# A change to a kernel

A Trainium2 kernel in raw Bass. Each change is traced through the code before it is run; then its result is given, and at the end why.

## The inputs

From the reference program:

~~~python
D_MODEL = 1024
BATCH = 1
SEQ = 256
DEPTH = 2
MEM_LEN = 256
EPS = 1e-6
RW_HEAD = 64
RW_HEADS = D_MODEL // RW_HEAD
RW_DECAY_LORA = 64
RW_AAA_LORA = 64
RW_MV_LORA = 32
RW_GN_EPS = 64e-5
GDN_HEAD = 128
GDN_HEADS = D_MODEL // GDN_HEAD
GDN_CONV = 4
GDN_CHUNK = 64
MLA_HEADS = 8
MLA_HEAD = D_MODEL // MLA_HEADS
MLA_Q_RANK = 256
MLA_KV_RANK = 256
IDX_HEADS = 8
IDX_HEAD = 64
TOPK_MAX = 256
Q_BLOCK = 128
XA_HEADS = 4
XA_HEAD = D_MODEL // XA_HEADS
D_FF = 2816
N_EXPERTS = 8
TOP_K = 2
D_FF_EXPERT = 3584
N_DENSE = (DEPTH + 1) // 2
N_MOE = DEPTH // 2
A_SPLITS = (D_MODEL, D_MODEL, D_MODEL, RW_DECAY_LORA, RW_AAA_LORA)
B_SPLITS = (3 * D_MODEL, GDN_HEADS, GDN_HEADS)
C_SPLITS = (MLA_Q_RANK, MLA_KV_RANK, IDX_HEAD, IDX_HEADS)
A_IN = sum(A_SPLITS)
B_IN = sum(B_SPLITS)
C_IN = sum(C_SPLITS)
G_IN = 3 * D_MODEL
D_IN = A_IN + B_IN + C_IN + G_IN
kernel_name = 'hybrid_rwkv7_gdn_dsa_moe_block'
~~~

The reference program's inputs, by name, type and shape:

~~~text
x: float32 [1, 256, 1024]
mem: float32 [1, 256, 1024]
norm_mix: float32 [2, 1024]
w_in: float32 [2, 1024, 9944]
rw_mu: float32 [2, 3200]
rw_w0: float32 [2, 1024]
rw_w2: float32 [2, 64, 1024]
rw_a0: float32 [2, 1024]
rw_a2: float32 [2, 64, 1024]
rw_k_k: float32 [2, 1024]
rw_k_a: float32 [2, 1024]
rw_r_k: float32 [2, 16, 64]
rw_gn_g: float32 [2, 1024]
rw_gn_b: float32 [2, 1024]
rw_v0: float32 [1, 1024]
rw_v1: float32 [1, 1024, 32]
rw_v2: float32 [1, 32, 1024]
gdn_conv: float32 [2, 4, 3072]
gdn_A_log: float32 [2, 8]
gdn_dt_bias: float32 [2, 8]
gdn_norm_g: float32 [2, 128]
mla_q_norm: float32 [2, 256]
mla_w_uq: float32 [2, 256, 1024]
mla_kv_norm: float32 [2, 256]
mla_w_uk: float32 [2, 256, 8, 128]
mla_w_uv: float32 [2, 256, 8, 128]
idx_w_q: float32 [2, 256, 512]
idx_k_g: float32 [2, 64]
idx_k_b: float32 [2, 64]
w_mix_out: float32 [2, 1024, 1024]
mem_norm: float32 [1024]
norm_xattn: float32 [2, 1024]
xa_w_q: float32 [2, 1024, 1024]
xa_w_kv: float32 [2, 1024, 2048]
xa_w_o: float32 [2, 1024, 1024]
norm_ffn: float32 [2, 1024]
ffn_w_gate: float32 [1, 1024, 2816]
ffn_w_up: float32 [1, 1024, 2816]
ffn_w_down: float32 [1, 2816, 1024]
moe_router: float32 [1, 1024, 8]
moe_w_gate: float32 [1, 8, 1024, 3584]
moe_w_up: float32 [1, 8, 1024, 3584]
moe_w_down: float32 [1, 8, 3584, 1024]
final_norm: float32 [1024]
~~~

## The kernel

This version passes the check below. Parts that the changes do not touch are left out, as marked.

~~~python
import itertools
import math
from contextlib import ExitStack
import numpy as np
import concourse.bass as bass
from concourse import mybir
F32 = mybir.dt.float32
ALU = mybir.AluOpType
ACT = mybir.ActivationFunctionType
AX = mybir.AxisListType
P = 128
D = 1024
T = 256
LAYERS = 2
KT = D // P
# ... lines 16 to 25 left out
NE = 8
# ... lines 27 to 34 left out
LEAST = 96
# ... lines 36 to 48 left out
CONSTS = [("ident", 128), ("ones", 128), ("blk", 128), ("maskbd", 128), ("antibd", 128),
# ... lines 50 to 55 left out
def make_consts():
# ... lines 57 to 59 left out
    same = (s // 64 == t // 64)
    strict, incl = sm < tm, sm <= tm
    c = {
        "ident": s == t, "ones": np.ones((P, P)), "blk": same, "maskbd": same, "antibd": ~same,
        "maskGA": np.where(t < 64, strict, incl), "maskGB": np.where(t < 64, incl, strict),
# ... lines 65 to 75 left out
SEMS = ("in_dma par_dma mem_dma wl_dma slot0 slot1 slot2 slot3 slot4 slot5 weights_used "
# ... lines 77 to 85 left out
        "w_hi w_lo wb_used f_hi act_f ffn_full silu act_t f_lo rt_full rt_d rt_e "
        "mo_xT mo_tok mo_m mo_A mo_yb mo_g0 mo_xg mo_used mo_act mo_tr mo_ah mo_al "
        "mo_gat mo_GA mo_gtr mo_GT mo_y mo_sc mo_x").split()
class Counter:
# ... lines 90 to 93 left out
    def inc(self, name):
        self.sent[name] = self.sent.get(name, 0) + 1
        self.latest = name
        return self.sems[name], 1
    def last(self):
        return self.sems[self.latest], self._at(self.latest, self.sent[self.latest])
    def need(self, name, k=1, spare=0, view=None):
        n = self.seen[name, view] = self.seen.get((name, view), 0) + k
        return self._at(name, n - spare) if n > spare else None
    def skip(self, name, k, view=None):
        self.seen[name, view] = self.seen.get((name, view), 0) + k
# ... lines 105 to 107 left out
        per = self.loop[1]
# ... lines 109 to 113 left out
def build(nc, x, mem, consts, params, w_in, w2, a2, v1, v2, w_uq, w_uk, w_uv, w_qI, w_mix, xa_q, xa_kv, xa_o,
          ff_g, ff_u, ff_d, router, me_g, me_u, me_d, final_norm, v_first, out):
    ctx = ExitStack()
    with ctx:
        def sb(name, shape):
            return ctx.enter_context(nc.sbuf_tensor(name, shape, F32))
        S = {n: ctx.enter_context(nc.semaphore(n)) for n in SEMS}
        bank = [ctx.enter_context(nc.psum_tensor(f"bank{i}", [P, 512], F32)) for i in range(8)]
        xt = sb("xt", [P, TT, D])
        feat = sb("feat", [P, KT, T])
# ... lines 124 to 128 left out
        gates = sb("gates", [P, TT, NE])
        rout = sb("rout", [P, KT, NE])
        rtmp = sb("rtmp", [P, 64])
# ... lines 132 to 136 left out
        at = 0
        def view(buf, start, *shape):
            v = buf[:, start:start + math.prod(shape)]
            names = "abcd"[:len(shape)]
            if len(shape) > 1:
                v = v.rearrange(f"p ({' '.join(names)}) -> p {' '.join(names)}", **dict(zip(names, shape)))
            return v
        def area(*shape):
            nonlocal at
            v = view(arena, at, *shape)
# ... lines 147 to 149 left out
        yflat = yacc[:, :, :].rearrange("p a b -> p (a b)")
        xn = view(arena, NORM_AT, TT, D)
        sqj = view(arena, NORM_AT + TT * D, D)
        rkv = area(24, T)
        qkv = view(ring, MIX_SLOTS * SLOT, 27, TAPS)
# ... lines 155 to 162 left out
        vfirst = view(arena, vf_at, KT, T)
# ... lines 164 to 170 left out
        X1, BK, VV = view(yflat, 0, 4, P), view(yflat, 512, 8, P), view(yflat, 1536, 4, P)
        RW_INV = [(Ym1, Wl[:, 0:2]), (X1, Wl[:, 2:4])]
        at = BASE
        gt = area(10, T)
        g8, b8, ab = rkv[:, 16], rkv[:, 17], rkv[:, 18:22]
        gbt = view(arena, 22 * T, TT, 16)
# ... lines 177 to 186 left out
        gVU, gW = area(2, 4, P), view(arena, ab_at, 4, T)
# ... lines 188 to 196 left out
        gt_b = view(arena, inv_at, 10, T)
        kq_b, dec_b = view(arena, ab_at, TT, 2, P), view(arena, ab_at + 512, TT, P)
# ... lines 199 to 209 left out
        at = KT * T
        kf = area(KT, T)
        cqk, kI = rkv[:, 18:22], rkv[:, 23]
        wI = view(rtmp, 0, TT, 8)
        at = BASE + 1040 + 1024
# ... lines 215 to 224 left out
        at = NORM_AT + TT * D + D
        kf_x, vt_x = area(KT, T), area(TT, D)
        at = 0
        def parts(*shape):
            a = area(math.prod(shape)).bitcast(mybir.dt.bfloat16)
            return [view(a, i * math.prod(shape), *shape) for i in range(2)]
# ... lines 231 to 235 left out
        BF16 = mybir.dt.bfloat16
        at = NORM_AT + TT * D + D
        xtok = view(area(2 * D).bitcast(BF16), 0, 2, TT, D)
        pick = view(area(TT * T).bitcast(BF16), 0, 2, TT, T)
        ident_b = area(P // 2).bitcast(BF16)
        gpick, GT = area(TT, T), area(TT, T)
# ... lines 242 to 247 stand in the diff
        def C(name, a=0, b=None):
            lo, w = CCOL[name]
            return cs[:, lo + a:lo + (w if b is None else b)]
        def pc(l, name, j=0):
            return par[:, l, PCOL[name] + j:PCOL[name] + j + 1]
        def b4(ap, n=4):
            return ap.unsqueeze(1).to_broadcast([ap.shape[0], n, ap.shape[1]])
        def bk(i, lo=0, w=512):
            return bank[i][:, lo:lo + w]
# ... lines 257 to 260 left out
        def beside(main, side, per=1, turns=None):
# ... lines 262 to 280 left out
        def woven(main, other, side, n, ahead=lambda k: True, skip=0):
            for k, _ in enumerate(main):
                if ahead(k):
                    fill(side, n)
                if k >= skip:
# ... lines 286 to 300 left out
        def both(main, other, side, n, late=False):
# ... lines 302 to 380 left out
        def side_round(n, point):
            e, f = n // STEPS, n % STEPS
            kind, r = SIDE.get((f, point), (None, 0))
            if kind == "g":
                return (kind, e + 1, r) if e < NE - 1 else (None, 0, 0)
# ... lines 386 to 388 left out
        def view_of(shape):
            return lambda b: view(ring, b * FFN_SLOT, *shape)
        class Stream:
            def __init__(self):
                self.n, self.last, self.count = 0, {}, [0] * MIX_SLOTS
# ... lines 394 to 424 left out
        def side_banks(l):
# ... lines 426 to 430 left out
            for n, units in enumerate(tiles):
                k = next(k for k, e in enumerate(ends) if starts[n] < e)
                b = 3 if free[k] and banks and banks[-1][0] == 7 and starts[n + 1] <= ends[k] else 7
                banks.append((b, last.get(b)))
# ... lines 435 to 438 left out
        def _(sp):
# ... lines 440 to 467 left out
            for l in range(LAYERS):
# ... lines 469 to 471 left out
                for i, ch in enumerate(mix_chunks(l)):
# ... lines 473 to 475 left out
                    if not l and i == MIX_SLOTS:
                        sp.dma_start(rout[:, :, :], rows(router)).then_inc(S["rout_dma"], 16)
# ... lines 478 to 486 left out
                if l == 0:
                    for ch in ffn_chunks(ff_g[0], ff_u[0], ff_d[0], FF):
                        b = ring_free(0, base)
                        for _, shape, src, _, _ in ch:
                            sp.dma_start(view(ring, b * FFN_SLOT, *shape), src).then_inc(S[f"slot{b}"], 16)
# ... lines 492 to 510 left out
        def _(pe):
# ... lines 512 to 514 left out
            mm, tr_ = nc.tensor.matmul, nc.tensor.transpose
            def tr(o, i_):
                return tr_(o, i_, C("ident")[0:i_.shape[0], 0:i_.shape[0]])
# ... lines 518 to 526 left out
            def unread(n, b):
                for _ in range(n):
                    mm(bk(b), C("ident"), C("cumask"), start=True, stop=True)
# ... lines 530 to 724 left out
            def front_rw(cp):
# ... lines 726 to 752 left out
                mm(bk(6), C("blk"), tw(4), start=True, stop=True).then_inc(S["rw_nrm"], 1)
# ... lines 754 to 756 left out
                mm(bk(0), C("blk"), tw(5), start=True, stop=True).then_inc(S["rw_sums"], 1)
# ... lines 758 to 772 left out
            def rwkv(l):
# ... lines 774 to 827 left out
                for i in range(4):
                    mm(bk(GN_BANK[i]), C("blk"), branch[:, 2 * i:2 * i + 2, :], start=True, stop=True).then_inc(S["gn_m"], 1)
                fill(side, 4)
                for i in range(4):
                    pe.wait_ge(S["gn_sq"], c.need("gn_sq"))
                    mm(bk(GN_BANK[i]), C("blk"), tmp[:, 2 * i:2 * i + 2, :], start=True, stop=True).then_inc(S["gn_v"], 1)
# ... lines 834 to 883 left out
            def front_gd(heads, bufs):
                gt, kq, dec, (b_bc, b_ss, b_kk, b_tr) = bufs
                for h in heads:
# ... lines 887 to 890 left out
                    mm(bk(b_ss), C("ones"), gt[:, 0:2, :], start=True, stop=True).then_inc(S["gd_ss"], 1)
# ... lines 892 to 930 left out
            def head_norm(pairs):
                for i in range(pairs):
                    yield
                    pe.wait_ge(S["gt_sq"], c.need("gt_sq"))
                    mm(bk(2), C("ones"), gt[:, 0:2, :], start=True, stop=True).then_inc(S["gt_ss"], 1)
# ... lines 936 to 970 left out
            def attention(heads, kt, kf, vt, side=None):
# ... lines 972 to 981 left out
                for h in range(heads):
# ... lines 983 to 985 left out
                    for s in range(TT):
                        for qt in range(TT):
                            m = tr(bk(4 + h % 2, 256 * s + P * qt, P), Pr[:, h % 2, qt * 256 + s * P:qt * 256 + (s + 1) * P])
# ... lines 989 to 1005 left out
            def cross(kf, vt):
# ... lines 1007 to 1014 left out
                def turned(h):
                    pe.wait_ge(S["at_p"], c.need("at_p"))
                    for s in range(TT):
                        for qt in range(TT):
                            m = tr(bk(4 + h % 2, 256 * s + P * qt, P), Pr[:, h % 2, qt * 256 + s * P:qt * 256 + (s + 1) * P])
# ... lines 1020 to 1035 left out
            def mla(l, keys):
                pe.wait_ge(S["ml_sq"], c.need("ml_sq"))
                for i in range(4):
                    m = mm(bk(2, 256 * (i // 2), T), C("ones"), mt[:, i, :], start=i % 2 == 0, stop=i % 2 == 1)
# ... lines 1040 to 1043 left out
                mm(bk(3, 0, T), C("blk"), kI, start=True, stop=True).then_inc(S["kI_m"], 1)
                fill(keys, 2)
                pe.wait_ge(S["kI_v"], c.need("kI_v"))
                mm(bk(3, T, T), C("blk"), mt[:, 4, :], start=True, stop=True).then_inc(S["kI_var"], 1)
                for _ in keys:
                    pass
                unread(4, 4)
# ... lines 1051 to 1071 left out
                proj_chunks(4, feat)
                attention(8, 1, kf, vt, values_beside())
            def to_residual(src, merging=False):
# ... lines 1075 to 1088 left out
                c.skip("x_new", 4)
            def xattn(l):
                proj_chunks(4, feat)
# ... lines 1092 to 1096 left out
            def weights_of(*shape):
# ... lines 1098 to 1100 left out
                return [view(w_parts[b][i], 0, *shape) for i in range(2)]
            def ffn(steps):
                for f in range(steps):
                    wg = weights_of(KT, 2 * P)
                    wu = weights_of(KT, 2 * P)
                    for j in range(2):
                        b = ngu[0] % 4
                        ngu[0] += 1
                        due = c.need("act_t", 1, spare=4, view="bank")
# ... lines 1110 to 1139 left out
                c.skip("x_new", 4)
            nact = [0]
            bufs_owed = [0]
            def gather(e, r, o):
                part, k0 = r // 4, 2 * (r % 4)
                for k in range(2):
                    for t in range(TT):
                        m = mm(bk(o, k * T, T), xtok[:, part, t, (k0 + k) * P:(k0 + k + 1) * P], pick[:, e % 2, t, :],
                               start=t == 0, stop=t == 1)
# ... lines 1149 to 1159 stand in the diff
                    for t in range(TT):
                        o = bank[4 + 2 * part + t][:, :].bitcast(BF16)
# ... lines 1162 to 1175 stand in the diff
                for r in range(8):
                    gather(0, r, r)
# ... lines 1178 to 1184 stand in the diff
                    pe.wait_ge(S["w_lo"], nff[0])
                    return [view(w_parts[b][i], 0, *shape) for i in range(2)]
                def up(n, phase):
                    e = n // STEPS
                    w = part_of(4, FE_STEP), part_of(4, FE_STEP)
                    for p in range(2):
# ... lines 1191 to 1222 left out
                def turned(e, r, o):
                    pe.wait_ge(S["mo_y"], 4 * (e + 1))
                    for d in range(4):
                        m = tr(bk(o, d * P, P), yT[:, 4 * (r % 2) + d, (r // 2) * P:(r // 2 + 1) * P])
                    m.then_inc(S["mo_tr"], 1)
                def weights_of_slots(e, o):
                    pe.wait_ge(S["mo_GA"], e + 1)
                    for s in range(TT):
                        for t in range(TT):
                            m = tr(bk(o, s * T + t * P, P), gpick[:, t, s * P:(s + 1) * P])
# ... lines 1233 to 1259 left out
                for n in range(NE * STEPS):
                    if n % STEPS == 0:
                        e = n // STEPS
                        pe.move_shape([width[e % 2]], [[(1, counts[e])]])
                        pe.wait_ge(S["mo_gat"], 8 * (e + 1))
                    up(n, 0)
                    side(n, 0)
                    up(n, 2)
                    side(n, 1)
                    if n:
                        down(n - 1, 0)
# ... lines 1271 to 1276 stand in the diff
                down(last, 1)
                for r in range(4):
                    pe.wait_ge(S["mo_act"], 2 * last + 2)
                    turned(NE - 1, r, (0, 1, 2, 3)[r])
                for r in range(4):
                    scatter(NE - 1, r, 4 + r % 3)
                    if r == 2:
                        pe.wait_ge(S["mo_x"], 4 * (NE - 1) + 1)
            pe.wait_ge(S["par_dma"], c.need("par_dma", 32))
            for l in range(LAYERS):
# ... lines 1287 to 1295 left out
                if l == 0:
                    unread(2, 3)
# ... lines 1298 to 1302 left out
        def _(pool):
# ... lines 1304 to 1314 left out
            def scaled(l, h):
# ... lines 1316 to 1322 left out
                nc.gpsimd.tensor_tensor(gAT[:, h], gAT[:, h], b4(C("gdnmask", P, 2 * P), 2), ALU.mult).then_inc(S["gd_pool"], 1)
# ... lines 1324 to 1328 left out
            for q in range(2 * NE * STEPS):
# ... lines 1330 to 1334 left out
        def _(act):
# ... lines 1336 to 1341 left out
            def norm_scale(src, final=False, x_new=(0, 0)):
# ... lines 1343 to 1355 left out
                sc.activation(xn[:, 0, :], src[:, 0, :], ACT.Copy, scale=small[:, 6:7]).then_inc(*c.inc("norm_x0"))
            def norm_gain(gain, l, dst):
                for k in range(KT // 2):
# ... lines 1359 to 1361 left out
                    sc.activation(dst[:, k, :], bk(4 + k // 2, (k % 2) * 256, T), ACT.Copy, scale=pc(l, gain, k)).then_inc(*c.inc("feat_ready"))
                c.skip("norm_T", 2)
            nproj = [0]
            def side_evac(dst, src, **kw):
                act.wait_ge(S["proj_full"], c.need("proj_full"))
                act.wait_ge(*c.last())
                sc.activation(dst, src, ACT.Copy, **kw).then_inc(*c.inc("proj_evac"))
            def evac(dst, f=ACT.Copy, **kw):
# ... lines 1370 to 1375 left out
            def inverted(sets, corners=False):
                if corners:
                    for i in range(len(sets)):
                        act.wait_ge(S["inv_V"], c.need("inv_V"))
                        act.wait_ge(*c.last())
                        sc.activation(gB[64:P, i, 0], bk4(4 + i)[64:P, :, 0:64], ACT.Copy).then_inc(*c.inc("inv_VU"))
                for b in range(LEVELS):
                    for i, (nt, xt_, vu, w) in enumerate(sets):
                        straight, crossed = inv_halves(i)
                        act.wait_ge(S["inv_V"], c.need("inv_V"))
                        sc.activation(vu[:, 0:2], straight, ACT.Copy).then_inc(*c.inc("act_step"))
                        sc.activation(vu[HALF[0], 2:4], crossed[HALF[1]], ACT.Copy).then_inc(*c.inc("inv_VU"))
# ... lines 1388 to 1390 left out
                for i, (nt, xt_, vu, w) in enumerate(sets):
                    act.wait_ge(S["inv_V"], c.need("inv_V"))
                    straight, crossed = inv_halves(i)
                    for h, p_ in enumerate(HALF):
                        sc.activation(xt_[p_, 0:2, p_], straight[p_, :, 64:P], ACT.Copy).then_inc(*c.inc("act_step"))
                    for h, p_ in enumerate(HALF):
                        sc.activation(xt_[p_, 2:4, p_], crossed[HALF[1 - h], :, 64:P], ACT.Copy).then_inc(*c.inc("inv_XT" if h else "act_step"))
                yield 1
                if corners:
                    for i in range(len(sets)):
                        act.wait_ge(S["inv_V"], c.need("inv_V"))
                        act.wait_ge(*c.last())
                        sc.activation(gB[0:64, i, 1], bk(4 + i, 0, T)[0:64].rearrange("p (a b) -> p a b", a=4), ACT.Copy).then_inc(*c.inc("inv_VU"))
# ... lines 1404 to 1417 left out
            def gdn_beside(l):
# ... lines 1419 to 1427 left out
                for h in range(2):
                    sc.activation(qkv[0:8, 25 + h, 3:3 + T], bk(banks[24], h * T, T)[32 * h:32 * h + 8], ACT.Copy).then_inc(*c.inc("proj_evac" if h else "act_step"))
# ... lines 1430 to 1435 left out
            def front_rw(l, cp):
                def values(p):
                    j = 2 * cp + p
                    act.wait_ge(*c.last())
                    sc.activation(VV[0:64, :, 64:128], rkv[0:64, 16 + j, :].rearrange("p (a b) -> p a b", a=4), ACT.Copy).then_inc(*c.inc("act_step"))
                    act.wait_ge(*c.last())
                    sc.activation(VV[64:128, :, 0:64], rkv[64:128, 16 + j, :].rearrange("p (a b) -> p a b", a=4), ACT.Copy).then_inc(*c.inc("rw_vv"))
                def turned(dst):
                    act.wait_ge(S["rw_tr"], c.need("rw_tr"))
                    act.wait_ge(*c.last())
                    sc.activation(dst, bk4(6), ACT.Copy).then_inc(*c.inc("rw_tm"))
# ... lines 1447 to 1490 left out
            def recur_rw(g):
                for q in range(RW_CHUNKS):
# ... lines 1493 to 1495 left out
                    sc.activation(branch[:, 4 * g:4 * g + 4, 64 * q:64 * q + 64], bk(5, 0, T).rearrange("p (a b) -> p a b", a=4), ACT.Copy).then_inc(*c.inc("rc_Of"))
                    yield
            def rwkv(l):
# ... lines 1499 to 1511 left out
                if l:
                    act.wait_ge(S["vlow_full"], c.need("vlow_full"))
                    act.wait_ge(*c.last())
                    sc.activation(vlo[0:32, :], bk(2, 0, T)[0:32], ACT.Copy).then_inc(*c.inc("vlow"))
# ... lines 1516 to 1581 left out
            def front_gd(l, heads, bufs):
                gt, kq, dec, (b_bc, b_ss, b_kk, b_tr) = bufs
                for h in heads:
# ... lines 1585 to 1605 left out
                    sc.activation(ktm[:, h, :], bk(b_tr, 0, P), ACT.Copy, scale=small[:, 32 + h:33 + h]).then_inc(*c.inc("act_step"))
                    act.wait_ge(*c.last())
                    sc.activation(vtm[:, h].rearrange("p a b -> p (a b)"), bk(b_tr, P, T), ACT.Copy).then_inc(*c.inc("gd_tm"))
                    yield
            def recur_gd(g):
                for t in range(TT):
# ... lines 1612 to 1616 left out
                    sc.activation(branch[:, 4 * g:4 * g + 4, t * P:(t + 1) * P], bk4(6), ACT.Copy).then_inc(*c.inc("gr_Of"))
# ... lines 1618 to 1663 left out
            def attention(heads, kt, masked, side=None):
# ... lines 1665 to 1672 left out
                for h in range(heads):
# ... lines 1674 to 1677 left out
                    sc.activation(PT[:, h % 2, :], bk(4 + h % 2), ACT.Copy).then_inc(*c.inc("at_PT"))
                    for d in range(kt):
# ... lines 1680 to 1682 left out
                        sc.activation(branch[:, j, :], bk(6 + j % 2, 0, T), ACT.Copy).then_inc(*c.inc("at_Of"))
# ... lines 1684 to 1687 left out
            def cross():
# ... lines 1689 to 1696 left out
                for h in range(4):
                    act.wait_ge(S["at_T"], c.need("at_T"))
                    act.wait_ge(*c.last())
                    sc.activation(PT[:, h % 2, :], bk(4 + h % 2), ACT.Copy).then_inc(*c.inc("at_PT"))
                    if h < 2:
                        weights(h + 2)
                    for j in (2 * h, 2 * h + 1):
                        act.wait_ge(S["at_O"], c.need("at_O"))
                        act.wait_ge(*c.last())
                        sc.activation(branch[:, j, :], bk(6 + j % 2, 0, T), ACT.Copy).then_inc(*c.inc("at_Of"))
# ... lines 1707 to 1743 left out
            def high_part():
# ... lines 1745 to 1751 left out
                sc.activation(w_parts[b][0], ring[:, b * FFN_SLOT:(b + 1) * FFN_SLOT], ACT.Copy).then_inc(*c.inc("w_hi"))
# ... lines 1753 to 1763 left out
            def moe():
                made = [2]
                def hi():
# ... lines 1767 to 1772 left out
                    sc.activation(w_parts[b][0], ring[:, b * FFN_SLOT:(b + 1) * FFN_SLOT], ACT.Copy).then_inc(S["w_hi"], 1)
                def gathered(e, r, o=7):
                    act.wait_ge(S["mo_g0"], 8 * e + r + 1)
                    k0 = 2 * (r % 4)
                    sc.activation(xg[:, e % 2, r // 4, k0:k0 + 2, :], bk(o).rearrange("p (a b) -> p a b", a=2), ACT.Copy).then_inc(S["mo_gat"], 1)
# ... lines 1778 to 1783 left out
                def hidden_hi(q):
# ... lines 1785 to 1787 left out
                    sc.activation(act_parts[0][:, 2 * (q % 4):2 * (q % 4) + 2, :], sil[:, q % 4], ACT.Copy).then_inc(S["mo_ah"], 1)
                def outputs(e):
                    act.wait_ge(S["mo_used"], used(STEPS * (e + 1), 5 if e < NE - 1 else 1))
                    if e:
                        act.wait_ge(S["mo_yb"], 4 * e)
                    for b in range(4):
                        sc.activation(yT[:, 2 * b:2 * b + 2, :], bk(3 + b).rearrange("p (a b) -> p a b", a=2), ACT.Copy).then_inc(S["mo_y"], 1)
                def turned(e, r, o=7):
# ... lines 1796 to 1799 left out
                    sc.activation(yb[:, r // 2, h * 512:(h + 1) * 512], bk(o), ACT.Copy).then_inc(S["mo_yb"], 1)
                def weights_of_slots(e, o=7):
                    act.wait_ge(S["mo_gtr"], e + 1)
                    if e:
                        act.wait_ge(S["mo_sc"], 4 * e)
                    sc.activation(GT, bk(o).rearrange("p (a b) -> p a b", a=2), ACT.Copy).then_inc(S["mo_GT"], 1)
                def side(n, point):
                    kind, e, r = side_round(n, point)
                    if kind == "g":
                        gathered(e, r)
                    if kind == "y":
# ... lines 1811 to 1816 stand in the diff
                act.wait_ge(S["rt_d"], c.need("rt_d"))
                sc.activation(small[:, 44:46], small[:, 42:44], ACT.Exp).then_inc(*c.inc("rt_e"))
                for r in (0, 2, 4, 6):
                    gathered(0, r, r)
                hi()
                hi()
                for n in range(NE * STEPS):
                    e, f = n // STEPS, n % STEPS
                    more = n < NE * STEPS - 1
# ... lines 1826 to 1847 left out
                weights_of_slots(NE - 1)
                outputs(NE - 1)
                for r in range(4):
                    turned(NE - 1, r, r)
            act.wait_ge(S["par_dma"], 32)
            sc.activation(small[0:1, 78:79], par[0:1, 0, 0:1], ACT.Copy).then_inc(*c.inc("act_step"))
            act.wait_ge(S["in_dma"], 16)
            for l in range(LAYERS):
                if l:
                    act.wait_ge(S["x_new"], c.need("x_new", 4))
                norm(xt, "norm_mix", l, feat)
                if not l:
                    act.wait_ge(S["mem_dma"], 16)
                    norm_scale(yflat.rearrange("p (a b) -> p a b", a=TT))
                rwkv(l)
                mla(l, gdn(l))
                norm(xt, "norm_xattn", l, feat, (3, 1))
# ... lines 1865 to 1867 left out
                norm(xt, "norm_ffn", l, feat, (3, 1))
                c.skip("feat_half", 8 if l else 12)
                act.wait_ge(*c.last())
                for k in (0, 4):
                    if k:
                        act.wait_ge(S["feat_half"], c.need("feat_half", 4))
                    sc.activation(feat_parts[0][:, k:k + 4], feat[:, k:k + 4, :], ACT.Copy).then_inc(*c.inc("f_hi"))
# ... lines 1875 to 1879 left out
            act.wait_ge(S["mo_x"], 4 * NE)
            norm(xt, None, 0, None)
        @block.vector
        def _(dve):
# ... lines 1884 to 1891 left out
            def norm_scale(src, final=False):
                dve.wait_ge(S["norm_ss"], c.need("norm_ss", 2))
                v.tensor_scalar(small[:, 2:4], small[:, 0:2], 1.0 / D, EPS, ALU.mult, ALU.add).then_inc(*c.inc("norm_ms"))
# ... lines 1895 to 1898 left out
                for t in range(TT) if final else (1,):
                    if final:
                        if t == 0:
                            dve.wait_ge(S["par_dma"], 48)
                        v.scalar_tensor_tensor(yflat[:, t * D:(t + 1) * D], src[:, t, :], small[:, 6 + t:7 + t],
# ... lines 1904 to 1908 left out
            def norm_gain(gain, l, dst):
                c.skip("norm_T", 2)
# ... lines 1911 to 1918 left out
            def convs(l):
                for n in range(24):
# ... lines 1921 to 1924 left out
                    for i in range(1, 4):
                        if i == 2:
                            yield
                        v.scalar_tensor_tensor(dst, qkv[:, n + 1, i:i + T], pc(l, "conv", 24 * i + n), dst,
                                                 ALU.mult, ALU.add).then_inc(*c.inc("raw_free" if i == 3 else "dve_step"))
                        dve.wait_ge(*c.last())
                    yield
            def gated(g, first):
                c.skip("proj_evac", KT)
                for i in range(2):
                    t = slice(4 * i, 4 * i + 4)
                    dve.wait_ge(S["gate_sig"], c.need("gate_sig"))
                    v.tensor_tensor(yacc[:, t, :] if first else branch[:, t, :], g[:, t, :], branch[:, t, :], ALU.mult).then_inc(*c.inc("dve_step"))
                    dve.wait_ge(*c.last())
                    if not first:
                        v.tensor_tensor(yacc[:, t, :], yacc[:, t, :], branch[:, t, :], ALU.add).then_inc(*c.inc("dve_step"))
                        dve.wait_ge(*c.last())
            def inverted(sets, corners=False):
                q4 = lambda ap: ap.rearrange("p (a b) -> p a b", a=4)
                c.skip("inv_V", len(sets) if corners else 0)
                for b in range(LEVELS):
                    for i, (nt, xt_, vu, w) in enumerate(sets):
                        dve.wait_ge(S["inv_F"], c.need("inv_F"))
                        v.tensor_tensor(q4(w[:, b % 2, :]), q4(bk(2 + i, 0, T)), b4(C("level", 64 * b, 64 * b + 64)), ALU.mult).then_inc(*c.inc("inv_W"))
# ... lines 1949 to 1958 left out
                c.skip("inv_V", len(sets) * (2 if corners else 1))
# ... lines 1960 to 1972 left out
            def front_rw(l, cp):
# ... lines 1974 to 1983 left out
                for p in range(2):
                    v.tensor_scalar(bon[:, p, :], icl[:, p, :], -1.0, pc(l, "k_a", j + p), ALU.add, ALU.mult).then_inc(*c.inc("dve_step"))
                    dve.wait_ge(*c.last())
                v.scalar_tensor_tensor(kx, bon, 1.0, k_, ALU.add, ALU.mult).then_inc(*c.inc("dve_step"))
# ... lines 1988 to 1992 left out
                v.tensor_tensor_scan(cum.rearrange("p a b -> p (a b)"), C("cumask"), sig.rearrange("p a b -> p (a b)"), 0.0, ALU.mult, ALU.add).then_inc(*c.inc("dve_step"))
# ... lines 1994 to 1998 left out
                v.tensor_tensor(k_, bank[0][:, :].rearrange("p (a b) -> p a b", a=2), v_, ALU.mult).then_inc(*c.inc("dve_step"))
                dve.wait_ge(*c.last())
                dve.wait_ge(S["rw_sqrt"], c.need("rw_sqrt"))
                v.tensor_tensor(kk, kk, nrm, ALU.mult).then_inc(*c.inc("dve_step"))
                dve.wait_ge(*c.last())
                v.tensor_tensor(icl, kk, icl, ALU.mult).then_inc(*c.inc("dve_step"))
# ... lines 2005 to 2011 left out
                    v.tensor_tensor(BK[p_, :, za], split(icl, p_), split(cum, p_), ALU.mult).then_inc(*c.inc("dve_step"))
                    dve.wait_ge(*c.last())
                    v.tensor_tensor(BK[p_, :, zb], split(kx, p_), split(cum, p_), ALU.mult).then_inc(*c.inc("dve_step"))
# ... lines 2015 to 2022 left out
                    v.tensor_copy(wc[:, s + p, :], dec_[:, p, 63:T:64]).then_inc(*c.inc("dve_step"))
# ... lines 2024 to 2026 left out
                for p in range(2):
                    dve.wait_ge(S["rw_G"], c.need("rw_G"))
                    v.tensor_tensor(GA[:, s + p], bk4(0), b4(C("maskGA")), ALU.mult).then_inc(*c.inc("dve_step"))
                    dve.wait_ge(*c.last())
                    v.tensor_tensor(GB[:, s + p], bk4(1), b4(C("maskGB")), ALU.mult).then_inc(*c.inc("rw_N"))
# ... lines 2032 to 2034 left out
            def rwkv(l):
                pad_raw()
                for n in range(25):
                    dst = rkv[:, n, :] if n < 24 else lora
                    dve.wait_ge(S["proj_evac"], c.need("proj_evac"))
                    v.tensor_tensor(dst, raw[:, n % 4, 2:258], raw[:, n % 4, 3:259], ALU.subtract).then_inc(*c.inc("dve_step"))
                    dve.wait_ge(*c.last())
                    v.scalar_tensor_tensor(dst, dst, pc(l, "mu", n), raw[:, n % 4, 3:259], ALU.mult, ALU.add).then_inc(*c.inc("raw_free"))
# ... lines 2043 to 2048 left out
                if l:
                    dve.wait_ge(S["mem_dma"], 48)
                    for j in range(KT):
                        d = tmp[:, 2 + j % 2, :]
                        v.tensor_tensor(d, vfirst[:, j, :], rkv[:, 16 + j, :], ALU.subtract).then_inc(*c.inc("dve_step"))
                        dve.wait_ge(*c.last())
                        dve.wait_ge(S["vres_sig"], c.need("vres_sig"))
                        v.tensor_tensor(d, d, tmp[:, j % 2, :], ALU.mult).then_inc(*c.inc("dve_step"))
                        dve.wait_ge(*c.last())
                        v.tensor_tensor(rkv[:, 16 + j, :], rkv[:, 16 + j, :], d, ALU.add).then_inc(*c.inc("vres_done"))
# ... lines 2059 to 2078 left out
                for i in range(4):
                    o, m = branch[:, 2 * i:2 * i + 2, :], tmp[:, 2 * i:2 * i + 2, :]
                    dve.wait_ge(S["gn_m"], c.need("gn_m"))
                    v.scalar_tensor_tensor(o, b2(GN_BANK[i]), -1.0 / 64, o, ALU.mult, ALU.add).then_inc(*c.inc("dve_step"))
# ... lines 2083 to 2085 left out
                for i in range(4):
                    dve.wait_ge(S["gn_v"], c.need("gn_v"))
                    v.tensor_scalar(tmp[:, 2 * i:2 * i + 2, :], b2(GN_BANK[i]), 1.0 / 64, GN_EPS, ALU.mult, ALU.add).then_inc(*c.inc("gn_var"))
                    dve.wait_ge(*c.last())
                for i in range(4):
                    o = branch[:, 2 * i:2 * i + 2, :]
                    dve.wait_ge(S["gn_sd"], c.need("gn_sd"))
                    v.tensor_tensor(o, o, tmp[:, 2 * i:2 * i + 2, :], ALU.mult).then_inc(*c.inc("dve_step"))
                    dve.wait_ge(*c.last())
                    for j in (2 * i, 2 * i + 1):
                        v.tensor_scalar(branch[:, j, :], branch[:, j, :], pc(l, "gn_g", j), pc(l, "gn_b", j), ALU.mult, ALU.add).then_inc(*c.inc("dve_step"))
                        dve.wait_ge(*c.last())
                    v.tensor_tensor(o, o, rkv[:, 8 + 2 * i:10 + 2 * i, :], ALU.add).then_inc(*c.inc("gn_y" if i == 3 else "dve_step"))
                    dve.wait_ge(*c.last())
                dve.wait_ge(S["gd_abs"], c.need("gd_abs"))
                v.tensor_tensor(ab[0:8, 2, :], ab[0:8, 2, :], ab[0:8, 3, :], ALU.add).then_inc(*c.inc("dve_step"))
                dve.wait_ge(*c.last())
                v.tensor_scalar(ab[0:8, 2, :], ab[0:8, 2, :], small[0:8, 8:9], -1.0, ALU.mult, ALU.mult).then_inc(*c.inc("dve_step"))
                dve.wait_ge(*c.last())
                for t in range(TT):
                    s = slice(t * P, t * P + P)
                    v.tensor_tensor_scan(g8[0:8, s], C("ones")[0:8, :], ab[0:8, 2, s], 0.0, ALU.mult, ALU.add).then_inc(*c.inc("gd_g" if t else "dve_step"))
                    dve.wait_ge(*c.last())
                gated(gate_rw, True)
            def recur_rw(g):
# ... lines 2111 to 2116 left out
                for q in range(RW_CHUNKS):
# ... lines 2118 to 2122 left out
                    if q < RW_CHUNKS - 1:
                        dve.wait_ge(S["rc_S"], c.need("rc_S"))
                        if q:
                            v.tensor_tensor(Stmp, q4(4), Sst[q % 2], ALU.add).then_inc(*c.inc("dve_step"))
# ... lines 2127 to 2132 left out
            def front_gd(l, heads, bufs):
                t2 = lambda ap: ap.rearrange("p (a b) -> p a b", a=2)
                gt, kq, dec, (b_bc, b_ss, b_kk, b_tr) = bufs
                for h in heads:
# ... lines 2137 to 2139 left out
                        v.tensor_scalar(dec[:, t, :], bk(b_bc, t * P, P), gbt[:, t, h:h + 1], 0.0, ALU.subtract, ALU.min).then_inc(*c.inc("dve_step"))
                        dve.wait_ge(*c.last())
                    v.tensor_scalar(small[:, 24 + h:25 + h], gbt[:, 0, h:h + 1], -1.0, bk(b_bc, P - 1, 1), ALU.mult, ALU.add).then_inc(*c.inc("gd_dif"))
# ... lines 2143 to 2147 left out
                    v.tensor_tensor(gt[:, 3, :], k_, gt[:, 7, :], ALU.mult).then_inc(*c.inc("dve_step"))
                    dve.wait_ge(*c.last())
                    v.scalar_tensor_tensor(kq[:, :, 1, :], t2(q_), P ** -0.5, t2(gt[:, 6, :]), ALU.mult, ALU.mult).then_inc(*c.inc("dve_step"))
# ... lines 2151 to 2163 left out
                v.tensor_copy(gbt, bk(4, 0, 32).rearrange("p (a b) -> p a b", a=2)).then_inc(*c.inc("dve_step"))
# ... lines 2165 to 2177 left out
            def head_norm(l, pairs):
                t2 = lambda ap: ap.rearrange("p (a b) -> p a b", a=2)
                dve.wait_ge(S["gr_Of"], c.need("gr_Of", 2))
                for i in pairs:
# ... lines 2182 to 2186 left out
                    v.tensor_scalar(gt[:, 2:4, :], t2(bk(2)), 1.0 / P, EPS, ALU.mult, ALU.add).then_inc(*c.inc("gt_ms"))
# ... lines 2188 to 2200 left out
                        v.tensor_tensor(gR, src, bk4(0), ALU.subtract).then_inc(*c.inc("dve_step"))
# ... lines 2202 to 2217 left out
            def attention(heads, masked, merge):
                neg = negm.rearrange("p a b -> p (a b)")
                def largest(h):
                    dve.wait_ge(S["at_L"], c.need("at_L"))
                    if masked:
                        v.tensor_tensor(Lm[:, h % 2, :], bk(2 + h % 2), neg, ALU.add).then_inc(*c.inc("dve_step"))
# ... lines 2224 to 2227 left out
                    v.tensor_reduce(amax[:, h % 2, :], src.rearrange("p (a b) -> p a b", a=2), AX.X, ALU.max,
# ... lines 2229 to 2245 left out
            def cross():
                def largest(h):
                    dve.wait_ge(S["at_L"], c.need("at_L"))
                    v.tensor_reduce(amax[:, h % 2, :], bk((2, 3, 0, 1)[h]).rearrange("p (a b) -> p a b", a=2), AX.X, ALU.max,
# ... lines 2250 to 2264 left out
            def mla(l):
# ... lines 2266 to 2269 left out
                v.scalar_tensor_tensor(kI, bk(3, 0, T), -1.0 / 64, kI, ALU.mult, ALU.add).then_inc(*c.inc("dve_step"))
# ... lines 2271 to 2274 left out
                v.tensor_scalar(mt[:, 4, :], bk(3, T, T), 1.0 / 64, EPS, ALU.mult, ALU.add).then_inc(*c.inc("kI_ms"))
                dve.wait_ge(*c.last())
                v.tensor_scalar(mt[:, 0:2, :], bk(2).rearrange("p (a b) -> p a b", a=2), 1.0 / 256, EPS,
                                  ALU.mult, ALU.add).then_inc(*c.inc("ml_ms"))
# ... lines 2279 to 2284 left out
                v.tensor_scalar(kI, kI, pc(l, "kI_b"), None, ALU.add).then_inc(*c.inc("kI_n"))
# ... lines 2286 to 2294 left out
                c.skip("proj_evac", 44)
                for n in range(16):
# ... lines 2297 to 2302 left out
                    else:
                        v.scalar_tensor_tensor(score[:, qt, :], rl[n % 4], w_, score[:, qt, :], ALU.mult, ALU.add).then_inc(*c.inc("ix_free"))
                        dve.wait_ge(*c.last())
                v.tensor_tensor(score, score, C("fill").rearrange("p (a b) -> p a b", a=2), ALU.add).then_inc(*c.inc("dve_step"))
# ... lines 2307 to 2313 left out
                v.tensor_scalar(negm, score, (FILL + TAKEN) / 2, -1.0, ALU.is_le, ALU.add).then_inc(*c.inc("dve_step"))
                dve.wait_ge(*c.last())
                v.scalar_tensor_tensor(negm, negm, 1e30, C("fill").rearrange("p (a b) -> p a b", a=2), ALU.mult, ALU.add).then_inc(*c.inc("dve_step"))
                dve.wait_ge(*c.last())
                c.skip("at_Of", 8 * l)
                c.skip("proj_evac", KT)
                dve.wait_ge(S["gate_sig"], c.need("gate_sig", 2))
                def merge(h):
                    dve.wait_ge(S["at_Of"], c.need("at_Of"))
                    v.tensor_tensor(gate_ml[:, h, :], gate_ml[:, h, :], branch[:, h, :], ALU.mult).then_inc(*c.inc("dve_step"))
                    dve.wait_ge(*c.last())
                    v.tensor_tensor(yacc[:, h, :], yacc[:, h, :], gate_ml[:, h, :], ALU.add).then_inc(*c.inc("merged"))
                    dve.wait_ge(*c.last())
                attention(8, True, merge)
            def residual():
                for h in range(2):
                    for t in range(TT):
                        dve.wait_ge(S["mix_full"], c.need("mix_full"))
                        o = xt[:, t, h * 512:(h + 1) * 512]
                        v.tensor_tensor(o, bk(4 + 2 * h + t), o, ALU.add).then_inc(*c.inc("x_new"))
# ... lines 2334 to 2342 left out
            def ffn(steps, e=None, more=False):
# ... lines 2344 to 2359 left out
                for t in range(TT):
                    for h in range(2):
                        o = xt[:, t, h * 512:(h + 1) * 512]
                        if e is None:
                            v.tensor_tensor(o, bk(4 + 2 * t + h), o, ALU.add).then_inc(*c.inc("x_new"))
                        else:
                            v.scalar_tensor_tensor(o, bk(4 + 2 * t + h), gates[:, t, bass.ds(e, 1)], o, ALU.mult, ALU.add
                                                   ).then_inc(*c.inc("x_new"))
                dve.wait_ge(*c.last())
# ... lines 2369 to 2376 stand in the diff
                    dve.wait_ge(*c.last())
                    v.tensor_tensor(s, src, m.unsqueeze(2).to_broadcast([P, TT, NE]), ALU.is_equal).then_inc(*c.inc("dve_step"))
                    dve.wait_ge(*c.last())
                    for t in range(TT):
                        v.tensor_tensor_scan(cum[:, t, :], C("ones")[:, 0:NE], s[:, t, :], 0.0, ALU.mult, ALU.add).then_inc(*c.inc("dve_step"))
                        dve.wait_ge(*c.last())
                    v.scalar_tensor_tensor(s, cum, 1.0, s, ALU.is_equal, ALU.mult).then_inc(*c.inc("dve_step"))
                    dve.wait_ge(*c.last())
                m1, m2 = small[:, 38:40], small[:, 40:42]
                first_max(lg, m1, s1)
                v.scalar_tensor_tensor(l2, s1, -1e30, lg, ALU.mult, ALU.add).then_inc(*c.inc("dve_step"))
                dve.wait_ge(*c.last())
                first_max(l2, m2, s2)
                v.tensor_tensor(small[:, 42:44], m2, m1, ALU.subtract).then_inc(*c.inc("rt_d"))
                v.tensor_tensor(mk, s1, s2, ALU.add).then_inc(*c.inc("mo_m"))
                dve.wait_ge(*c.last())
# ... lines 2393 to 2398 stand in the diff
                dve.wait_ge(*c.last())
                v.reciprocal(p1, p2).then_inc(*c.inc("dve_step"))
                dve.wait_ge(*c.last())
                v.tensor_tensor(p2, e2, p1, ALU.mult).then_inc(*c.inc("dve_step"))
                dve.wait_ge(*c.last())
                v.tensor_tensor(s1, s1, p1.unsqueeze(2).to_broadcast([P, TT, NE]), ALU.mult).then_inc(*c.inc("dve_step"))
                dve.wait_ge(*c.last())
                v.tensor_tensor(s2, s2, p2.unsqueeze(2).to_broadcast([P, TT, NE]), ALU.mult).then_inc(*c.inc("dve_step"))
                dve.wait_ge(*c.last())
                v.tensor_tensor(gates[:, :, :], s1, s2, ALU.add).then_inc(*c.inc("dve_step"))
                dve.wait_ge(*c.last())
            def places():
                def step(i):
# ... lines 2412 to 2419 stand in the diff
                if e >= 2:
                    dve.wait_ge(S["mo_g0"], 8 * (e - 1))
                for t in range(TT):
                    i = v.tensor_scalar(pick[:, e % 2, t, :], C("slot"), rm[:, t, e:e + 1], None, ALU.is_equal)
                i.then_inc(*c.inc("mo_A"))
            def moe():
                def lo():
# ... lines 2427 to 2436 left out
                def scattered(e, r, o=7):
# ... lines 2438 to 2440 left out
                    v.tensor_tensor(x_, bk(o), x_, ALU.add).then_inc(S["mo_x"], 1)
                def weighted(e):
                    if e:
                        dve.wait_ge(S["mo_gtr"], e)
                    for t in range(TT):
                        i = v.tensor_scalar(gpick[:, t, :], C("slot"), rm[:, t, e:e + 1], gates[:, t, e:e + 1], ALU.is_equal, ALU.mult)
# ... lines 2447 to 2449 left out
                    if kind == "s":
                        scattered(e, r)
                v.tensor_copy(ident_b, C("ident")).then_inc(*c.inc("mo_xT"))
                route()
                places()
                for r in (1, 3, 5, 7):
# ... lines 2456 to 2461 stand in the diff
                    e, f = n // STEPS, n % STEPS
                    more = n < NE * STEPS - 1
                    if f == 0 and e < NE - 1:
                        picked(e + 1)
                    if f == 5:
                        weighted(e)
# ... lines 2468 to 2484 left out
                for r in range(4):
                    scattered(NE - 1, r, 4 + r % 3)
                dve.wait_ge(S["mo_x"], 4 * NE)
            dve.wait_ge(S["par_dma"], 32)
            dve.wait_ge(S["in_dma"], 16)
            for l in range(LAYERS):
                norm(xt, "norm_mix", l, feat)
                if not l:
                    dve.wait_ge(S["mem_dma"], 16)
                    norm_scale(yflat.rearrange("p (a b) -> p a b", a=TT))
# ... lines 2495 to 2498 left out
                norm(xt, "norm_xattn", l, feat)
                c.skip("proj_evac", 8)
# ... lines 2501 to 2504 left out
                norm(xt, "norm_ffn", l, feat)
                for k in (0, 4):
                    dve.wait_ge(S["f_hi"], c.need("f_hi"))
                    v.tensor_tensor(feat_parts[1][:, k:k + 4], feat[:, k:k + 4, :], feat_parts[0][:, k:k + 4], ALU.subtract).then_inc(*c.inc("f_lo"))
# ... lines 2509 to 2537 left out
def kernel(**inputs):
# ... lines 2539 to 2543 left out
    for n in _WEIGHTS:
# ... lines 2545 to 2547 left out
        if n == "moe_router":
            a = a.reshape(D, NE)
# ... lines 2550 to 2558 left out
~~~

## The check

Each version is built for the chip and then run in the instruction-level simulator with its race detector on. The run must end, and the outputs must be finite and agree with the reference within bounds. A version can fail by a data race, a semaphore race, a deadlock, NaN or inf, wrong values, a read of memory that it has not written, or a refusal by the build. The simulator fills memory that was never written with NaN and refuses most reads of bytes that still belong to an earlier tile.

## Change 1, to the kernel above

~~~diff
--- before.py
+++ after.py
@@ -242,6 +242,7 @@
         xg = view(area(2 * KT * T).bitcast(BF16), 0, 2, 2, KT, T)
         sil = view(yflat, 0, 4, 2, T)
         yT = view(arena, NORM_AT, KT, T)
+        rlog = view(yflat, 0, T)
         yb = feat[:, :, :].rearrange("p a b -> p (a b)").rearrange("p (a d) -> p a d", a=TT)
         mk, rm = area(TT, NE), area(TT, NE)
         cnt, widths = area(NE), area(NE).bitcast(mybir.dt.int32)
@@ -1149,11 +1150,16 @@
                 m.then_inc(S["mo_g0"], 1)
             def moe_route():
                 pe.wait_ge(S["rout_dma"], 16)
+                for k in range(KT):
+                    q = 32 * (k % 4)
+                    m = mm(bk(2)[q:q + NE, 0:T], rout[:, k, :], feat[:, k, :], start=k < 4, stop=k >= 4)
+                m.then_inc(S["rt_full"], 1)
+                pe.wait_ge(S["rt_e"], 1)
                 for t in range(TT):
-                    for k in range(KT):
-                        m = mm(bk(3, 8 * t, 8), feat[:, k, t * P:(t + 1) * P], rout[:, k, :], start=k == 0, stop=k == KT - 1)
-                        if t and k == KT - 1:
-                            m.then_inc(S["rt_full"], 1)
+                    for g in range(4):
+                        q = 32 * g
+                        m = tr_(bk(3, 32 * t + NE * g, NE), rlog[q:q + NE, t * P:(t + 1) * P], C("ident")[q:q + NE, q:q + NE])
+                m.then_inc(S["rt_full"], 1)
                 pe.wait_ge(S["f_lo"], 4)
                 pe.wait_ge(S["mo_xT"], 1)
                 for part in range(2):
@@ -1162,14 +1168,13 @@
                         for k in range(KT):
                             m = tr_(o[:, k * P:(k + 1) * P], feat_parts[part][:, k, t * P:(t + 1) * P], ident_b)
                         m.then_inc(S["mo_tok"], 1)
-                unread(2, 2)
                 pe.wait_ge(S["mo_m"], 1)
                 incl, ones = C("gdnmask", P, 2 * P), C("ones")
-                mm(bk(3, 16, 8), incl, mk[:, 0, :], start=True, stop=True)
-                mm(bk(3, 24, 8), incl, mk[:, 1, :], start=True, stop=False)
-                mm(bk(3, 24, 8), ones, mk[:, 0, :], start=False, stop=True)
-                mm(bk(3, 32, 8), ones, mk[:, 0, :], start=True, stop=False)
-                mm(bk(3, 32, 8), ones, mk[:, 1, :], start=False, stop=True).then_inc(S["rt_full"], 1)
+                mm(bk(3, 80, 8), incl, mk[:, 0, :], start=True, stop=True)
+                mm(bk(3, 88, 8), incl, mk[:, 1, :], start=True, stop=False)
+                mm(bk(3, 88, 8), ones, mk[:, 0, :], start=False, stop=True)
+                mm(bk(3, 96, 8), ones, mk[:, 0, :], start=True, stop=False)
+                mm(bk(3, 96, 8), ones, mk[:, 1, :], start=False, stop=True).then_inc(S["rt_full"], 1)
                 unread(2, 2)
                 pe.wait_ge(S["mo_xg"], 4)
                 pe.wait_ge(S["mo_A"], 1)
@@ -1178,7 +1183,9 @@
             def moe():
                 busy = [None]
                 width = [pe.shape_register(e) for e in range(2)]
-                counts = [pe.value_load(widths[0:1, e:e + 1], min_val=LEAST, max_val=T) for e in range(NE)]
+                def count(e):
+                    return pe.value_load(widths[0:1, e:e + 1], min_val=LEAST, max_val=T)
+                counts = [count(0)]
                 def part_of(*shape):
                     b = ff_slot(nff[0])
                     nff[0] += 1
@@ -1271,6 +1278,8 @@
                     side(n, 2)
                     if n:
                         down(n - 1, 1)
+                    if 0 < n < NE:
+                        counts.append(count(n))
                 last = NE * STEPS - 1
                 weights_of_slots(NE - 1, 7)
                 down(last, 0)
@@ -1811,6 +1820,8 @@
                         turned(e, r)
                     if kind == "w":
                         weights_of_slots(e)
+                act.wait_ge(S["rt_full"], 1)
+                sc.activation(rlog[0:96 + NE, :], bk(2)[0:96 + NE, 0:T], ACT.Copy).then_inc(*c.inc("rt_e"))
                 for part in range(2):
                     act.wait_ge(S["mo_tok"], 2 * part + 1)
                     sc.activation(xtok[:, part, 0, :], bank[4 + 2 * part][:, :].bitcast(BF16), ACT.Copy).then_inc(S["mo_xg"], 1)
@@ -2369,8 +2380,9 @@
             def route():
                 lg = small[:, 48:64].rearrange("p (a b) -> p a b", a=2)
                 s1, s2, cum, l2 = (view(rtmp, 16 * i, 2, 8) for i in range(4))
+                c.skip("rt_full", 1)
                 dve.wait_ge(S["rt_full"], c.need("rt_full"))
-                v.tensor_copy(lg, bk(3, 0, 16).rearrange("p (a b) -> p a b", a=2)).then_inc(*c.inc("dve_step"))
+                v.tensor_reduce(lg, bk(3, 0, 64).rearrange("p (a g b) -> p a b g", a=2, g=4), AX.X, ALU.add).then_inc(*c.inc("dve_step"))
                 dve.wait_ge(*c.last())
                 def first_max(src, m, s):
                     v.tensor_reduce(m, src, AX.X, ALU.max).then_inc(*c.inc("dve_step"))
@@ -2393,6 +2405,9 @@
                 for part in range(2):
                     dve.wait_ge(S["mo_tok"], 2 * part + 2)
                     v.tensor_copy(xtok[:, part, 1, :], bank[5 + 2 * part][:, :].bitcast(BF16)).then_inc(*c.inc("mo_xg"))
+            def shares():
+                s1, s2 = (view(rtmp, 16 * i, 2, 8) for i in range(2))
+                c.skip("rt_e", 1)
                 dve.wait_ge(S["rt_e"], c.need("rt_e"))
                 e2, p1, p2 = small[:, 44:46], small[:, 46:48], small[:, 64:66]
                 v.tensor_scalar(p2, e2, 1.0, None, ALU.add).then_inc(*c.inc("dve_step"))
@@ -2412,8 +2427,8 @@
                     i.then_inc(*c.inc("dve_step"))
                     dve.wait_ge(*c.last())
                 dve.wait_ge(S["rt_full"], c.need("rt_full"))
-                step(v.tensor_tensor(rm, bk(3, 16, 16).rearrange("p (a b) -> p a b", a=2), mk, ALU.mult))
-                step(v.tensor_copy(cnt, bk(3, 32, 8)))
+                step(v.tensor_tensor(rm, bk(3, 80, 16).rearrange("p (a b) -> p a b", a=2), mk, ALU.mult))
+                step(v.tensor_copy(cnt, bk(3, 96, 8)))
                 step(v.tensor_scalar(widths, cnt, float(LEAST), None, ALU.max))
                 picked(0)
             def picked(e):
@@ -2456,6 +2471,7 @@
                     dve.wait_ge(S["mo_g0"], r + 1)
                     k0 = 2 * (r % 4)
                     v.tensor_copy(xg[:, 0, r // 4, k0:k0 + 2, :], bk(r).rearrange("p (a b) -> p a b", a=2)).then_inc(S["mo_gat"], 1)
+                shares()
                 lo()
                 lo()
                 for n in range(NE * STEPS):
~~~

### Trace

1. The diff, hunk by hunk.
 - `rlog` is a new name for columns 0..255 of `yflat`, overlapping `sil`.
 - In `moe_route`, 8 matmuls go to bank 2 at partitions 0/32/64/96, then a wait on `rt_e`, then 8 transposes to bank 3 columns 0..63. `rt_full` now gets three increments.
 - One `unread(2, 2)` goes away. The place counts move from bank 3 columns 16..39 to 80..103.
 - `counts` is loaded one entry at a time.
 - ACT copies bank 2 to `rlog` and increments `rt_e`.
 - DVE reduces bank 3 into `lg`, skipping one `rt_full`.
 - The second half of `route` becomes `shares()`, which skips one `rt_e` and is called after the gather copies. `places` reads the new columns.

2. Router matmuls. `q = 32 * (k % 4)`. At k=0 the output is partitions 0..7, columns 0..255, start=True; k=3 writes 96..103, start=True. At k=4 the output is 0..7 again with start=False, stop=True; k=7 closes 96..103. Does one start wipe another group's bits? The Trainium skill's PSUM page measures the clear per bank and per 32-partition quadrant, and the four groups sit in four quadrants, so k=4..7 add to k=0..3. Each output is 256 fp32, half a bank. Operands `rout[:, k, :]` [128,8] and `feat[:, k, :]` [128,256] give [8,256]. These tiles differ in column position only, which that page allows in one bank.

3. Earlier users of bank 2. The write now comes before the `f_lo` wait. The latest printed earlier readers are the attention reductions, e.g. `bk((2, 3, 0, 1)[h])`. They precede the residual on DVE, then `x_new`, then the norm whose `feat` these matmuls consume. Bank 3 was written at this same point and is used by the same reductions. The order holds through the data in `feat`; the exact wait lines before the call are left out.

4. ACT copy. `act.wait_ge(S["rt_full"], 1)` and then `bk(2)[0:96 + NE, 0:T]`. Only 32 of the 104 partitions are fresh. Were the others ever written? `mm(bk(2), C("ones"), gt[:, 0:2, :], ...)` in `head_norm` fills all 128 partitions and 512 columns, so the stale rows are not unwritten memory. They are also never used: the transposes read `rlog[q:q + NE, ...]` only. PE stands at `pe.wait_ge(S["rt_e"], 1)` while ACT reads, so no bank conflict arises there.

5. `rlog` memory. `sil = view(yflat, 0, 4, 2, T)` covers 2048 columns, so all of `yflat` is given to the MoE phase. The latest earlier `yacc` users are the mixer merge and its projection, long before `norm_ffn`. The later `sil` writer needs PE results from `up`, which PE issues after the transposes. PE matmuls complete in program order, so the transposes have read `rlog` by then.

6. Transposes. For t=0, g=0: out `bk(3, 0, 8)`, input `rlog[0:8, 0:128]`, identity `[0:8, 0:8]`. For t=0, g=3: out column 24, input partitions 96..103, identity block `[96:104, 96:104]`. For t=1, g=3: column 56. Both inputs start on the same legal tile row, and the identity block is a true 8x8 identity. Output [128,8] is right.

7. Do these eight transposes collide? Inputs at partitions 0, 32, 64 and 96 with 8 rows are four row tiles, and all write all four quadrants of bank 3 with no wait between them. The skill's PSUM page says different row tiles may not access one bank at the same time, and reports error 1004 at 4 or more columns. On silicon this is a real hazard. Each address is disjoint and all eight are on one in-order engine. Whether the check's detector models overlap between two TensorE row tiles is not shown by the printed code; addresses alone show no conflict. This stays open as a risk.

8. `rt_full` counts: 1 after k=7, 2 after the last transpose, 3 after the place counts. ACT waits for 1. DVE does `c.skip("rt_full", 1)`, then need gives 2; `places` need gives 3. All increments come from PE. PE cannot reach 2 until ACT has copied, so ACT's wait has one meaning.

9. `rt_e` counts: the copy makes 1, the Exp makes 2. PE waits for 1; DVE skips 1 and waits for 2. Exp waits on `rt_d`, which DVE issues after the reduce. The chain is PE 1, ACT copy, PE 2, DVE `rt_d`, ACT Exp, DVE `shares`: no cycle.

10. The reduce. `"p (a g b) -> p a b g"` over 64 columns takes column 32a+8g+b, matching `32 * t + NE * g`. AX.X sums g into `lg` [128,2,8], one PSUM input. Since group g holds k=g and k=g+4, the sum is the full logit in fp32, only reordered.

11. Bank 3 afterwards. DVE reads columns 0..63 while PE writes banks 4..7 and then stops at `mo_m`, which comes after `mk`. The removed `unread(2, 2)` carried no increment, so no wait loses its partner. The new sums use 80..87, 88..95 and 96..103; each group closes before the next starts. `places` reads 80..95 and 96..103. `gather(0, 3, 3)` overwrites bank 3 only after `mo_A`, which follows `places`. The surviving `unread(2, 2)` writes bank 2 after ACT's read, by the `rt_e` wait.

12. `shares`. It reuses `s1`, `s2` at `rtmp` 0..31. The printed lines of `places` write `rm`, `cnt`, `widths` and `pick`, not `rtmp`. `e2` waits on `rt_e` 2. `gates` is first read in `weighted(0)` at f=5, after `shares()` on the same engine with its final `c.last()` wait. PE does not need `gates` for expert 0's gather, so no wait is starved.

13. `counts`. `count(0)` loads before the loop. At n=1 `count(1)` is appended, at n=7 `count(7)`. Expert e is used at n = e*STEPS, and STEPS exceeds 5 because f==5 occurs, so index 1 exists well before it is read. `widths` was complete before `mo_A`, for which PE has waited, and no printed line rewrites it.

14. Weighing. Counts, shapes, aliases and ordering close. The riskiest access is the set of row-tile transposes into bank 3. On the printed lines they are in queue order, write disjoint columns, and `m.then_inc(S["rt_full"], 1)` on the last gates the reader. A detector that models row-tile overlap would report a bank conflict; otherwise the forecast is a pass.

Verdict before the run: it passes the check (chance of passing: 69 in 100).

### Result

The version failed with a data race.

~~~text
PsumBankConflict: PSUM bank conflict (core 0): PE WRITE(bank3) and the earlier PE WRITE(bank3) both use PSUM bank 3, partitions 0-31, and nothing orders them: the earlier instruction is PE instruction #7529 and engine PE is only synchronized with PE instructions through #7528. PSUM collision: two Tensor Engine matmuls from different row tiles (stationary operands at SBUF partitions 0 and 32, tiling mode 32x128) write the same PSUM bank quadrant (partitions 0-127 and 0-127) without ordering. The PE array runs different row tiles of one tiling mode concurrently; on trn2 this is NRT error 1004 (PSUM_COLLISION) at 4 or more fp32 columns per matmul and silently wrong sums at 1-2 columns.
Prior Instruction I-10011 :  PE Matmult wait:S[rt_e]>=1 out=[dt.float32@bank3_set:[[512, 128], [1, 8]]] in=[dt.float32@cs_set:[[2880, 8], [1, 8]], dt.float32@yacc_set:[[2048, 8], [1, 128]]] start_tensor_calc=True stop_tensor_calc=True is_transpose=True tile_size=(32, 128) tile_position=(0, 0) 
Current Instruction I-10012 :  PE Matmult out=[dt.float32@bank3_set+8:[[512, 128], [1, 8]]] in=[dt.float32@cs_set+92192:[[2880, 8], [1, 8]], dt.float32@yacc_set+65536:[[2048, 8], [1, 128]]] start_tensor_calc=True stop_tensor_calc=True is_transpose=True tile_size=(32, 128) tile_position=(32, 0) 
~~~

## Trying a fix

Step 7 found this. I-10011 (g=0) and I-10012 (g=1) are its transposes, tile_position (0, 0) and (32, 0), both writing bank3 with no wait between them. Here each change of row tile needs a completion wait or an explicit drain; grouping by g needs only three and still reads fresh rows alone.

~~~diff
--- before.py
+++ after.py
@@ -1156,9 +1156,11 @@
                 m.then_inc(S["rt_full"], 1)
                 pe.wait_ge(S["rt_e"], 1)
-                for t in range(TT):
-                    for g in range(4):
-                        q = 32 * g
+                for g in range(4):
+                    q = 32 * g
+                    for t in range(TT):
                         m = tr_(bk(3, 32 * t + NE * g, NE), rlog[q:q + NE, t * P:(t + 1) * P], C("ident")[q:q + NE, q:q + NE])
-                m.then_inc(S["rt_full"], 1)
+                    m.then_inc(S["rt_full"], 1)
+                    if g < 3:
+                        pe.wait_ge(S["rt_full"], g + 2)
                 pe.wait_ge(S["f_lo"], 4)
                 pe.wait_ge(S["mo_xT"], 1)
@@ -2381,5 +2383,5 @@
                 lg = small[:, 48:64].rearrange("p (a b) -> p a b", a=2)
                 s1, s2, cum, l2 = (view(rtmp, 16 * i, 2, 8) for i in range(4))
-                c.skip("rt_full", 1)
+                c.skip("rt_full", 4)
                 dve.wait_ge(S["rt_full"], c.need("rt_full"))
                 v.tensor_reduce(lg, bk(3, 0, 64).rearrange("p (a g b) -> p a b g", a=2, g=4), AX.X, ALU.add).then_inc(*c.inc("dve_step"))
~~~

Each pair of transposes shares a row tile; PE waits for `rt_full` 2, 3 and 4 before the next tile. The last pair gives 5, which DVE now awaits after skipping 4, and the place sums give 6, which `places` awaits. ACT's wait for 1 is unchanged, and no cycle arises. The remaining risk is a fault in the later `shares`, `counts` or `rlog` reuse that the conflict hid. Chance of passing: 85 in 100.

The patched version passed the check.

The run confirms that three waits on `rt_full`, one at each change of row tile, and the skip of 4 satisfy the check; it was not run on a chip. The patch cures the fault: each tile's two writes complete before the next tile's start. It keeps the rest of the change. The printed code shows no second place to mend.

## Why change 1 failed

The deciding rule is the one that the Trainium skill's PSUM page gives: different row tiles must not access one bank at the same time, the ISA does not prevent it, and software has to synchronise them. Disjoint columns give no protection.

Before the change the logits came from matmuls whose operand `feat[:, k, t * P:(t + 1) * P]` spans all 128 partitions, so a single row tile wrote bank 3 there and queue order was enough.

The fault is real on a chip too: the page reports error 1004 for row tiles at 4 or more fp32 columns, and these writes have 8. This kernel was not run on one.

The trace in hindsight. Step 7 found the place and quoted the right rule, then let "Each address is disjoint and all eight are on one in-order engine" outweigh it. Neither half protects. The collision is placed at bank and quadrant, not address, and matmuls of different row tiles run concurrently although they start and complete in program order.

Doubt about the detector was a weak ground for a pass, since the check runs with its race detector on and the step itself called the hazard real on silicon.

Step 14 repeats the error by counting queue order and disjoint columns as closing the access. The counts in steps 8 and 9 hold for the failing version; in the patched version `rt_full` reaches 6, and DVE waits for 5 and then 6.

To carry over. When a change feeds TensorE small operands that start at different 32-partition offsets, take the row tile from the input's start partition and check that no two different row tiles of one tiling mode write one PSUM bank quadrant without a wait or an explicit drain, whatever their columns.
